# A change to a kernel

A Trainium2 kernel in raw Bass. Each change is traced through the code before it is run; then its result is given, and at the end why.

## The inputs

From the reference program:

~~~python
D_MODEL = 1024
BATCH = 1
SEQ = 256
DEPTH = 1
D_MIX = D_MODEL
ATTN_WIDTH = D_MIX // 2
CONV_WIDTH = D_MIX - ATTN_WIDTH
N_HEADS = 8
HEAD_DIM = ATTN_WIDTH // N_HEADS
CONV_KERNEL = 31
MOBA_BLOCK = 256
MOBA_TOPK = 3
Q_CHUNK = 64
ROPE_THETA = 10000.0
D_FF = -(-8 * D_MODEL // (3 * 256)) * 256
EPS = 1e-6
D_IN = 3 * ATTN_WIDTH + 2 * CONV_WIDTH
DEPTH_2 = 2
CHUNK = 64
HEAD_DIM_2 = 64
D_FF_2 = 2816
Q_BLOCK = 128
DSA_Q_BLOCK = 32
A_HEADS = D_MODEL // (4 * HEAD_DIM_2)
A_VDIM = 2 * HEAD_DIM_2
B_HEADS = D_MODEL // (2 * HEAD_DIM_2)
IDX_HEADS = 8
IDX_DIM = 32
TOPK_MAX = 256
C_HEADS = D_MODEL // HEAD_DIM_2
C_LEFT_CHUNKS = 8
MAX_REL = 256
REL_TABLE = MAX_REL + CHUNK
MIX_WIDTH = A_HEADS * A_VDIM + B_HEADS * HEAD_DIM_2
EVEN_SIZES = (2 * A_HEADS * HEAD_DIM_2, 2 * A_HEADS * HEAD_DIM_2, A_HEADS * A_VDIM,
              B_HEADS * HEAD_DIM_2, B_HEADS * HEAD_DIM_2, B_HEADS * HEAD_DIM_2,
              IDX_HEADS * IDX_DIM, IDX_DIM, IDX_HEADS)
def setup_inputs(seed=0):
    out = dict(first_inputs(seed))
    for name, value in second_inputs(seed + 1).items():
        if name != "x":
            out[name + "_2"] = value
    return out
def setup_inputs(seed=0):
    import zlib
    import numpy as np
    out = dict(_drawn_inputs(seed))
    spreads = {}
    factors = {'q_norm_g': 7.378,
     'k_norm_g': 6.8,
     'even_subln_2': 64.0,
     'odd_rel_bias_2': 4.661,
     'glu_b': 2.872,
     'conv_ln_g': 3.061,
     'norm2_g': 3.788,
     'norm_g_2': 3.266}
    for name, (base, spread) in spreads.items():
        noise = np.random.default_rng([zlib.crc32(name.encode()), seed]).standard_normal(out[name].shape)
        drawn = base * np.exp(spread * noise) if base else spread * noise
        out[name] = __import__('jax').numpy.asarray(drawn.astype(out[name].dtype))
    for name, factor in factors.items():
        out[name] = (out[name] * factor).astype(out[name].dtype)
    return out
~~~

## The kernel

This version passes the check below. Parts that the changes do not touch are left out, as marked.

~~~python
import math
from contextlib import ExitStack
import numpy as np
import concourse.bass as bass
from concourse import mybir
F32 = mybir.dt.float32
F32R = mybir.dt.float32r
ALU = mybir.AluOpType
ACT = mybir.ActivationFunctionType
AX = mybir.AxisListType
P = 128
S = 256
T = S // P
# ... lines 14 to 16 left out
UC = 256
UNIT = KT * UC
IC = (UC + 40) // 2
CHUNKS = FF // UC
HW = 512
# ... lines 22 to 24 left out
TAPS = 31
EPS = 1e-6
# ... lines 27 to 47 left out
def build(nc, a, out, phases):
    stack = ExitStack()
    with stack:
# ... lines 51 to 65 left out
        st = sb("st", [P, 160])
# ... lines 67 to 70 left out
        mean_w = sb("mean_w", [P, P])
# ... lines 72 to 75 left out
        psum = stack.enter_context(nc.psum_tensor("psum", [P, 8, 512], F32))
        bank = [psum[:, i, :] for i in range(8)]
# ... lines 78 to 110 left out
        for ph in phases:
            if ph["kind"] != "mix":
                continue
            if ph["which"] == "first":
                k, q, v = wv(6008, 4, S), wv(7032, 4, S), wv(8056, T, HW)
                V = dict(hpad=wv(2816, 4, S + TAPS - 1), acc=wv(3960, 4, S), sig=wv(0, 4, S), product=wv(4984, 2, 2, S), z=wv(2816, 4, S),
                         sq=g_row.rearrange("p (c s) -> p c s", c=4), inv=[wv(7032 + 512 * g, 512) for g in range(2)],
# ... lines 118 to 131 left out
                def row_scale(h, t):
                    at = root_at(2 * (h // 4) + 1) + 4 * t + h % 4
# ... lines 134 to 136 left out
            elif ph["which"] == "even":
# ... lines 138 to 155 left out
                at = 3 * HW
# ... lines 157 to 204 left out
        tap_added = sem("tap_added")
# ... lines 206 to 222 left out
        ms_ready = sem("ms_ready")
# ... lines 224 to 245 left out
        bank_free = [sem(f"bank_free{i}") for i in range(4)]
# ... lines 247 to 249 left out
        conv_ok = sem("conv_ok")
# ... lines 251 to 253 left out
        side_ok = sem("side_ok")
        setup_done = sem("setup_done")
        mean_ok = sem("mean_ok")
        cen_ok = sem("cen_ok")
        sq4_ok = sem("sq4_ok")
# ... lines 259 to 283 left out
        for ph in phases:
# ... lines 285 to 289 left out
            elif ph["kind"] == "mix":
# ... lines 291 to 293 left out
                n_rope += sum(u[3][0] in ("rope", "tail") for u in ph["units"])
                ph["left"] = []
                for j, u in enumerate(ph["units"]):
# ... lines 297 to 301 left out
                    ph["left"].append(uses[b])
# ... lines 303 to 313 left out
        for ph, following in zip(phases, phases[1:]):
# ... lines 315 to 334 left out
            return (pair_half, ph["half_at"][j]) if j in ph["half_at"] else (unit_used, ph["n0"] + j + 1)
        def rope_bank(r):
            return 6 + r % 2 if r < 4 else 2
        index_bank = (4, 5, 2, 3)
        def half_of(ph, i):
            g, kind, c = i // 4, i % 2, i % 4 // 2
# ... lines 341 to 353 stand in the diff
            def load(n, src, width=UC, by_rows=False, turn=0):
                if n >= RAWS:
                    sp.wait_ge(lo_done, n - RAWS + 1 + SLOTS * turn)
                sp.dma_start(raw_view(n, width, by_rows), src).then_inc(raw_in[n % RAWS], 16)
            for t in range(T):
                sp.dma_start(x_sb[:, t, :], a["x"][0, t * P:(t + 1) * P, :]).then_inc(x_in[t], 16)
            for ph in phases:
                n = ph["n0"]
                if ph["kind"] == "mix":
                    for w, c0, width, _ in ph["units"]:
# ... lines 364 to 373 left out
                elif ph["kind"] == "ffn":
# ... lines 375 to 386 left out
        def _(act):
# ... lines 388 to 398 left out
            def split_to(n):
                while cur[0] < min(n, N_UNITS):
                    split_hi(cur[0], widths.get(cur[0], UC))
                    cur[0] += 1
# ... lines 403 to 409 left out
            def square_mean(out, x, accum):
                nc.scalar.activation(out, x, ACT.Square, scale=D ** -0.5, accum_out=accum).then_inc(sq_done, 1)
                nx(sq_done)
            def edge_stats(ph, t, between=None):
# ... lines 414 to 416 left out
                if ph["take"] == "post":
                    for h in range(2):
# ... lines 419 to 421 left out
                        elif h:
                            act.wait_ge(yg_done, nx(yg_done, 2) - 1)
                        elif t == 0:
# ... lines 425 to 428 left out
                        square_mean(junk[:, t, h * 512:(h + 1) * 512], bank[i], st[:, 4 + i:5 + i])
# ... lines 430 to 463 left out
            def edge(ph):
                if ph["take"] == "input":
# ... lines 466 to 476 left out
                    nc.scalar.activation(tap_col, bank[3][:, 0:4 * TAPS], ACT.Copy).then_inc(params_ok, 1)
# ... lines 478 to 492 left out
            def ffn(ph):
# ... lines 494 to 515 left out
                def last_silu(t):
# ... lines 517 to 520 left out
                    ts = slice(t * UC, (t + 1) * UC)
# ... lines 522 to 547 left out
            def keep_rope(role, b):
# ... lines 549 to 554 left out
                elif role[0] != "tail":
                    src = src.rearrange("p (a s) -> p a s", a=2)
                nc.scalar.activation(role[2], src, ACT.Copy).then_inc(rope_kept, 1)
            def keep_unit(ph, j):
                act.wait_ge(*item_done(ph, j))
                b = ph["bank"][j]
                nc.scalar.activation(ph["units"][j][3][1], bank[b][:, :].rearrange("p (a s) -> p a s", a=2), ACT.Copy)\
                    .then_inc(bank_free[b], 1)
            def keep_pt(L, h):
                act.wait_ge(pt_done, L["h0"] + h + 1)
                if h >= 2:
                    act.wait_ge(o_done, L["h0"] + h - 1)
                nc.scalar.activation(pt_buf[:, h % 2, :], bank[5][:, 0:384], ACT.Copy).then_inc(pt_kept, 1)
# ... lines 568 to 575 left out
            def exps(L, h):
                act.wait_ge(nmax_ok, L["h0"] + h + 1)
                if h >= 2:
                    act.wait_ge(pt_done, L["h0"] + h - 1)
                for t, (lo, hi) in enumerate(((0, 128), (128, 384))):
                    c = 2 * h + t
                    nc.scalar.activation(p_buf[:, h % 2, lo:hi], s_buf[:, h % 2, lo:hi], ACT.Exp, scale=-1.0,
                                         bias=L["nmax"][:, c:c + 1], accum_out=L["sum"][:, c:c + 1]).then_inc(p_done, 1)
            def mix_first(ph):
# ... lines 585 to 587 left out
                def gate(j):
                    act.wait_ge(unit_used, n0 + j + 1)
                    b, i = ph["bank"][j], units[j][3][1]
                    for c in range(2):
                        ct = 2 * i + c
                        ins = nc.scalar.activation(V["sig"][:, ct, :], bank[b][:, c * S:(c + 1) * S], ACT.Sigmoid,
                                                   bias=p_col[:, GLU_B + 4 + ct:GLU_B + 5 + ct])
# ... lines 595 to 611 stand in the diff
                def square(j):
                    act.wait_ge(unit_used, n0 + j + 1)
                    r = seen.get(id(qsq_ok), 0)
                    if r:
                        act.wait_ge(qsq_read, r)
                    nc.scalar.activation(qsq, bank[ph["bank"][j]][:, :], ACT.Square).then_inc(qsq_ok, 1)
# ... lines 618 to 621 left out
                taps(2)
                split_to(5)
                taps(2)
                gate(2)
                taps(2)
                split_to(6)
                taps(2)
                split_to(7)
                taps(3)
                square(4)
                split_to(8)
                taps(2)
                split_to(9)
                square(5)
                taps(2)
                keep_rope(units[4][3], 7)
                taps(1)
                split_to(10)
                square(6)
                taps(2)
                keep_rope(units[5][3], 7)
                taps(1)
                split_to(11)
                keep_unit(ph, 7)
                exps(L, 0)
                act.wait_ge(lam_sum, 1)
                nc.scalar.activation(st[:, 22:24], st[:, 20:22], ACT.Exp).then_inc(lam_exp, 1)
                taps(2)
                exps(L, 1)
                keep_rope(units[6][3], 7)
                keep_pt(L, 0)
                taps(1)
                square(8)
                keep_pt(L, 1)
                taps(1)
                exps(L, 2)
                exps(L, 3)
# ... lines 659 to 687 stand in the diff
                    act.wait_ge(z_ok, g + 1)
                    for ct in range(2 * g, 2 * g + 2):
                        nc.scalar.activation(V["z"][:, ct, :], V["z"][:, ct, :], ACT.Silu, scale=p_col[:, LN_G + ct:LN_G + ct + 1],
                                             bias=p_col[:, LN_B + ct:LN_B + ct + 1]).then_inc(swish_ok, 1)
                    act.wait_ge(swish_ok, 2 * g + 2)
                    nc.scalar.activation(t_hi[:, 4 + 2 * g:6 + 2 * g, :], V["z"][:, 2 * g:2 * g + 2, :], ACT.Copy).then_inc(t_hi_ok, 1)
                split_to(ph["after"] + 1)
            def mix_even(ph):
# ... lines 696 to 705 left out
                def squares(g):
                    act.wait_ge(o_done, L["h0"] + 4 * g + 4)
                    for t in range(T):
                        for q in range(2):
                            i = 32 + 4 * g + 2 * t + q
                            nc.scalar.activation(V["oa1"][g][:, t, q * P:(q + 1) * P], L["o"](4 * g + 2 * q, t), ACT.Square, scale=P ** -0.5,
                                                 accum_out=st[:, i:i + 1]).then_inc(qsq_ok, 1)
# ... lines 713 to 720 left out
                keep_unit(ph, 4)
# ... lines 722 to 724 left out
                exps(L, 0)
                exps(L, 1)
# ... lines 727 to 729 left out
                exps(L, 2)
                exps(L, 3)
                kept(6)
                keep_unit(ph, 7)
                split_to(n0 + 12)
                keep_mixed(L, 1)
                exps(L, 4)
                exps(L, 5)
# ... lines 738 to 740 left out
                exps(L, 6)
                exps(L, 7)
# ... lines 743 to 747 left out
                keep_unit(ph, 10)
                squares(1)
                split_to(n0 + 15)
                exps(L, 8)
                exps(L, 9)
                group_hi(0, 6)
                keep_pt(L, 8)
                exps(L, 10)
                kept(11)
                keep_pt(L, 9)
                exps(L, 11)
                split_to(n0 + 16)
                kept(12)
                keep_pt(L, 10)
                split_to(n0 + 17)
                keep_unit(ph, 13)
                group_hi(1, 7)
                keep_pt(L, 11)
                exps(L, 12)
                exps(L, 13)
                keep_pt(L, 12)
# ... lines 769 to 789 left out
            def mix_odd(ph):
# ... lines 791 to 812 left out
                for j in range(1, 8):
# ... lines 814 to 823 left out
                    keep_pt(L, 2 * j - 2)
                    split_to(n0 + 10 + j)
                keep_pt(L, 13)
                exps(L, 14)
                exps(L, 15)
                split_to(n0 + 18)
                keep_pt(L, 14)
                keep_pt(L, 15)
                group_hi(3, 7, L)
                split_to(ph["after"] + 3)
            act.dma_start(g_line, phases[0]["g"].unsqueeze(0)).then_inc(line_in, 16)
# ... lines 835 to 837 left out
            for ph in phases:
                if ph["kind"] == "edge":
                    edge(ph)
                elif ph["kind"] == "ffn":
                    ffn(ph)
                elif ph["kind"] == "mix":
                    {"first": mix_first, "even": mix_even, "odd": mix_odd}[ph["which"]](ph)
        @block.gpsimd
        def _(pool):
# ... lines 847 to 851 left out
            nc.gpsimd.memset(mean_w[:, :], 1.0 / HW).then_inc(consts_set, 1)
            pool.wait_ge(consts_set, 2)
            def inv_root(v):
                pool.wait_ge(ms_ready, nx(ms_ready))
                nc.gpsimd.tensor_tensor(v, v, minus_half[:, 0:1].broadcast_to([P, v.shape[1]]), ALU.pow).then_inc(rstd_ready, 1)
            for t in range(T):
                inv_root(st[:, 2 + t:3 + t])
# ... lines 859 to 876 left out
            def scaled(L, h):
                pool.wait_ge(inverse_ok, h // 2 - 3)
                v = L["sum"][:, 2 * h:2 * h + 2]
# ... lines 880 to 882 left out
            for ph in phases:
                if ph.get("take") == "input":
                    pass
                elif ph["kind"] == "edge":
                    for t in range(T):
                        if ph["take"] == "post":
                            inv_root(st[:, 8 + t:9 + t])
                        if ph["g"] is not None:
                            inv_root(st[:, 2 + t:3 + t])
# ... lines 892 to 895 left out
                elif ph["kind"] == "mix" and ph["which"] == "first":
                    V = ph["views"]
                    added, built = [0], [0]
                    acc, product = V["acc"], V["product"]
                    def add(n):
                        for tap in range(added[0] + 1, added[0] + n + 1):
                            pool.wait_ge(tap_made, tap + 1)
                            if tap > 1:
                                pool.wait_ge(tap_added, tap - 1)
# ... lines 905 to 910 stand in the diff
                        added[0] += n
                    def build(n):
                        cols = tap_col.rearrange("p (k c) -> p k c", c=4)
                        for p in range(built[0], built[0] + n):
                            if p >= 2:
                                pool.wait_ge(piece_done, p - 1)
                            ct, lo, hi = PIECES[p]
                            shape = [P, hi - lo, P]
                            nc.gpsimd.tensor_tensor(V["diag"][:, 4 * (p % 2):4 * (p % 2) + hi - lo, :],
                                                    ident[:, :].unsqueeze(1).broadcast_to(shape),
                                                    cols[:, lo:hi, ct:ct + 1].broadcast_to(shape), ALU.mult).then_inc(diag_made, 1)
                        built[0] += n
                    def root(r):
                        inv_root(st[:, root_at(r):root_at(r) + 8])
                    pool.wait_ge(ident_in, 16)
                    pool.wait_ge(params_ok, 2)
                    pool.wait_ge(setup_done, 1)
                    build(2)
                    add(10)
                    root(0)
                    add(3)
# ... lines 932 to 944 stand in the diff
                    if posts:
                        pool.dma_start(g_row[:, :], posts[0]["row"].partition_broadcast(P)).then_inc(grow_in, 16)
                elif ph["kind"] == "mix" and ph["which"] == "even":
                    V, L, r0 = ph["views"], ph["views"]["L"], ph["r0"]
                    inv_root(st[:, 32:36])
                    inv_root(st[:, 36:40])
# ... lines 951 to 954 left out
                elif ph["kind"] == "mix":
# ... lines 956 to 967 left out
        def _(pe):
# ... lines 969 to 1006 left out
            def by_channels_second(n, b):
                wh, wl = w_cols(n)
                pe.wait_ge(hi_done, n + 1)
                for c in range(2):
                    o, cs = bank[b][:, c * S:(c + 1) * S], slice(c * P, (c + 1) * P)
# ... lines 1012 to 1039 left out
            def by_tokens_tile(n, b, t, width=UC, at=None):
# ... lines 1041 to 1043 left out
                at = t * UC if at is None else at
# ... lines 1045 to 1224 left out
            def first_four(ph, b0, b1, width=UC, then=None, ahead=2):
                n0 = ph["n0"]
                for j in range(4):
                    if ph["left"][j] > ph["bank"][0:j + 1].count(ph["bank"][j]):
                        pe.wait_ge(bank_free[ph["bank"][j]], ph["left"][j] - ph["bank"][0:j + 1].count(ph["bank"][j]))
# ... lines 1230 to 1296 left out
            def group_spread(L, lo, b):
                pe.wait_ge(sums_ok, nx(sums_ok))
                for pair in range(2):
                    for t in range(T):
                        for c in range(2):
                            at = 2 * (lo + 2 * pair + c) + t
                            mm = nc.tensor.matmul(bank[b][64 * c:64 * c + 64, pair * S + t * P:pair * S + (t + 1) * P],
                                                     L["sum"][:, at:at + 1].broadcast_to([P, 64]), ident[:, :], start=True, stop=True)
                mm.then_inc(sums_T, 1)
# ... lines 1306 to 1314 left out
            def mix_even(ph):
                V, n0, r0 = ph["views"], ph["n0"], ph["r0"]
                L, units, left = V["L"], ph["units"], ph["left"]
                lo0 = seen[id(t_lo_ok)]
                def tile(u, t):
                    b = ph["bank"][u]
                    if t == 0:
                        pe.wait_ge(bank_free[b], left[u] - 1)
                    first = [v for v in (u, u - 1) if v in ph["pairs"]]
                    if first:
                        mm = by_tokens_pair(n0 + first[0], b, u - first[0], ks=range(4 * t, 4 * t + 4))
                    else:
                        mm = by_tokens_tile(n0 + u, b, t)
                    if t:
                        mm.then_inc(*((pair_half, 1) if u in ph["pairs"] else (unit_used, 2 if first else 1)))
# ... lines 1330 to 1352 left out
                def mixed_out(pair):
                    if pair % 2 == 0:
                        u = (4, 7)[pair // 2]
                        pe.wait_ge(bank_free[ph["bank"][u]], left[u])
                    mixed_values(L, pair)
                def scores(h):
                    if h % 4 == 0:
                        pe.wait_ge(rope_kept, r0 + 4 + h // 2)
                    pair_scores(L, h)
                def turn(h):
                    head_turn(L, h)
                def values(h):
                    if h % 4 == 0:
                        u = (10, 13)[h // 4 - 2]
                        pe.wait_ge(bank_free[ph["bank"][u]], left[u])
                        pe.wait_ge(t_lo_ok, lo0 + h // 4 - 1)
                    at = h % 4 // 2 * S
                    pair_values(L, h, bank[4 + h // 4][:, at:at + S])
                def rows(u, t, rs=range(2)):
                    group_rows(ph, lo0, u, t, rs)
# ... lines 1373 to 1402 left out
                for u in (12, 13):
                    pe.wait_ge(bank_free[ph["bank"][u]], left[u])
# ... lines 1405 to 1427 left out
            def mix_odd(ph):
# ... lines 1429 to 1432 left out
                def half(i, between=None):
                    n, b, g, kind, c = half_of(ph, i)
                    pe.wait_ge(lo_done, n + 1)
                    if i < 3:
                        pe.wait_ge(bank_free[b], ph["left"][ph["bank"].index(b)])
# ... lines 1438 to 1440 left out
                def scores(h):
                    if h == 0:
                        pe.wait_ge(bank_free[3], ph["left"][3])
                    pe.wait_ge(qk_kept, h + 2)
                    pair_scores(L, h)
                def values(h):
                    if h >= 8 and h % 4 == 0:
                        pe.wait_ge(t_lo_ok, lo0 + h // 4 - 1)
                    at = h % 4 // 2 * S
                    pair_values(L, h, bank[6 + h // 4 % 2][:, at:at + S])
                def turn(h):
                    head_turn(L, h)
                def rows(u, t, rs=range(2), hs=range(2)):
                    group_rows(ph, lo0, u, t, rs, hs)
                for j in range(8):
                    half(2 * j, (lambda: turn(2 * j - 3)) if j >= 2 else None)
                    if j >= 1:
                        scores(2 * j - 2)
                    if j >= 2:
                        values(2 * j - 4)
# ... lines 1461 to 1469 left out
                scores(14)
                values(12)
# ... lines 1472 to 1477 left out
                values(14)
# ... lines 1479 to 1486 left out
            def mix_first(ph):
                V, n0, left = ph["views"], ph["n0"], ph["left"]
# ... lines 1489 to 1492 left out
                for j in range(2, 4):
                    if j == 2:
                        pe.wait_ge(params_ok, 2)
                    pe.wait_ge(bank_free[j - 2], left[j] - 1)
                    by_channels(n0 + j, ph["bank"][j])
                lo0 = seen[id(t_lo_ok)]
                def tile(u, t):
                    b = ph["bank"][u]
                    if t == 0:
                        pe.wait_ge(bank_free[b], left[u] - 1)
                    mm = by_tokens_tile(n0 + u, b, t)
                    if t:
                        mm.then_inc(unit_used, 1)
# ... lines 1506 to 1510 left out
                def scores(h):
                    pe.wait_ge(rope_kept, 2 if h < 4 else 4)
                    if h == 4:
                        pe.wait_ge(bank_free[0], left[8])
                    pair_scores(L, h)
                def turn(h):
                    head_turn(L, h)
                def values(h):
                    if h % 4 == 0:
                        u = (7, 9)[h // 4]
                        pe.wait_ge(bank_free[ph["bank"][u]], left[u])
                    at = h % 4 // 2 * S
                    pair_values(L, h, bank[6 + h // 4][:, at:at + S])
                def conv(p):
                    pe.wait_ge(diag_made, p + 1)
                    pe.wait_ge(bank_free[1], left[3])
                    if p == 0:
                        pe.wait_ge(nmax_ok, L["h0"] + 4)
                    ct, lo, hi = PIECES[p]
                    for tap in range(lo, hi):
                        mm = nc.tensor.matmul(bank[3][:, (ct - 2) * S:(ct - 1) * S], V["diag"][:, 4 * (p % 2) + tap - lo, :],
                                              V["hpad"][:, ct, tap:tap + S], start=tap == PE_TAPS[ct].start, stop=tap == TAPS - 1)
                    mm.then_inc(piece_done, 1)
# ... lines 1534 to 1546 stand in the diff
                        turn(0)
                    if i == 9:
                        turn(1)
                        scores(2)
                    if i == 10:
                        values(0)
# ... lines 1553 to 1587 stand in the diff
                pe.wait_ge(rstd_ready, ph["rstd"])
                for t in range(T):
                    mm = nc.tensor.matmul(bank[5][:, t * P:(t + 1) * P], st[:, 10 + t:11 + t].broadcast_to([P, P]), ident[:, :],
                                          start=True, stop=True)
                mm.then_inc(spread_ok, 1)
                rows(1, 0, (1,))
# ... lines 1594 to 1601 left out
            for ph in phases:
                if ph["kind"] == "edge":
                    edge(ph)
                elif ph["kind"] == "ffn":
                    ffn(ph)
                elif ph["kind"] == "mix":
                    {"first": mix_first, "even": mix_even, "odd": mix_odd}[ph["which"]](ph)
        @block.vector
        def _(dve):
# ... lines 1611 to 1622 left out
            def split_lo(n, width=UC, turn=0):
                dve.wait_ge(hi_done, n + 1 + turn * SLOTS)
                w = KT * width
                nc.vector.tensor_tensor(w_lo[:, n % SLOTS, 0:w], raw[:, n % RAWS, 0:w], w_hi[:, n % SLOTS, 0:w].bitcast(F32),
                                        ALU.subtract).then_inc(lo_done, 1)
            def split_to(n):
                while cur[0] < min(n, N_UNITS):
                    split_lo(cur[0], widths.get(cur[0], UC))
                    cur[0] += 1
            def split_pieces(n, pieces):
                for i in pieces:
                    dve.wait_ge(hi_done, n + 1)
                    at = slice(i * UNIT // 4, (i + 1) * UNIT // 4)
                    ins = nc.vector.tensor_tensor(w_lo[:, n % SLOTS, at], raw[:, n % RAWS, at], w_hi[:, n % SLOTS, at].bitcast(F32), ALU.subtract)
# ... lines 1637 to 1639 left out
            def edge_x(ph, t, between=None, late=None, early=None):
# ... lines 1641 to 1648 left out
                elif not ending:
                    dve.wait_ge(unit_used, ph["after"])
                def post_gain(h):
                    hv = slice(h * 512, (h + 1) * 512)
                    nc.vector.scalar_tensor_tensor(out=yg[:, t, hv], in0=bank[2 * t + h], scalar=ph["scale"],
                                                   in1=g_row[:, hv], op0=ALU.mult, op1=ALU.mult).then_inc(yg_done, 1)
                if take == "add":
                    for h in range(2):
                        hv = slice(h * 512, (h + 1) * 512)
                        nc.vector.tensor_tensor(x_sb[:, t, hv], bank[2 * t + h], x_sb[:, t, hv], ALU.add).then_inc(x_ready, 1)
                    nx(x_ready, 2)
                elif take == "post":
# ... lines 1661 to 1665 left out
                    nc.vector.tensor_scalar(st[:, 8 + t:9 + t], st[:, 4 + 2 * t:5 + 2 * t], st[:, 5 + 2 * t:6 + 2 * t], EPS,
                                            ALU.add, ALU.add).then_inc(ms_ready, 1)
# ... lines 1668 to 1685 left out
                nc.vector.tensor_scalar(st[:, 2 + t:3 + t], st[:, 12 + 2 * t:13 + 2 * t], st[:, 13 + 2 * t:14 + 2 * t], EPS,
                                        ALU.add, ALU.add).then_inc(ms_ready, 1)
# ... lines 1688 to 1696 left out
            def edge_turned(ph, t):
                if ph["g"] is None:
                    return
                for half in range(2):
                    dve.wait_ge(t_hi_ok, nx(t_hi_ok))
                    ks, ts = slice(4 * half, 4 * half + 4), slice(t * P, (t + 1) * P)
                    nc.vector.tensor_tensor(t_lo[:, ks, ts], bank[ph["xb"][t] + half].rearrange("p (k s) -> p k s", k=4),
                                            t_hi[:, ks, ts].bitcast(F32), ALU.subtract).then_inc(t_lo_ok, 1)
            def input_edge(ph):
                def mean_square(t):
# ... lines 1707 to 1711 left out
                    nc.vector.tensor_scalar(st[:, 2 + t:3 + t], st[:, 12 + 2 * t:13 + 2 * t], st[:, 13 + 2 * t:14 + 2 * t], EPS,
                                            ALU.add, ALU.add).then_inc(ms_ready, 1)
# ... lines 1714 to 1717 left out
                def turned(t, half):
# ... lines 1719 to 1723 left out
                    nc.vector.tensor_tensor(t_lo[:, ks, ts], bank[ph["xb"][t] + half].rearrange("p (k s) -> p k s", k=4),
                                            t_hi[:, ks, ts].bitcast(F32), ALU.subtract).then_inc(t_lo_ok, 1)
# ... lines 1726 to 1741 left out
                nc.vector.tensor_tensor(w_lo[:, 0, h], raw[:, 0, h], w_hi[:, 0, h].bitcast(F32), ALU.subtract).then_inc(half_lo, 1)
# ... lines 1743 to 1745 left out
            def edge(ph):
                if ph["take"] == "input":
# ... lines 1748 to 1751 left out
                    nc.vector.tensor_tensor(w_lo[:, 0, h], raw[:, 0, h], w_hi[:, 0, h].bitcast(F32), ALU.subtract).then_inc(lo_done, 1)
# ... lines 1753 to 1773 left out
            def ffn(ph):
# ... lines 1775 to 1796 left out
                def last_lo(t):
                    dve.wait_ge(prodhi_done, c0 + CHUNKS + t)
                    nc.vector.tensor_tensor(tile_of(f_lo[:, 0, :], t), bank[4 + t][:, 0:S].rearrange("p (c s) -> p c s", c=2),
                                            tile_of(f_hi[:, 0, :], t).bitcast(F32), ALU.subtract).then_inc(prodlo_done, 1)
# ... lines 1801 to 1805 left out
                def first_lo(c):
                    dve.wait_ge(prodhi_done, c0 + 1 + c)
                    nc.vector.tensor_tensor(f_lo[:, c, :], bank[4 + 2 * c][:, :], f_hi[:, c, :].bitcast(F32), ALU.subtract).then_inc(prodlo_done, 1)
# ... lines 1809 to 1828 left out
            def rope_parts(ph, j, tab):
                _, _, width, role = ph["units"][j]
# ... lines 1831 to 1838 left out
                at = UC if role[0] == "tail" else 0
# ... lines 1840 to 1849 left out
                nc.vector.tensor_tensor(s_[:, :, :, hd:dim], x[:, :, :, 0:hd], sin[:, :, :, hd:dim], ALU.mult)\
                    .then_inc(bank_free[b], 1)
                dve.wait_ge(bank_free[b], ph["left"][j])
                return r, c_, s_, qr[:, r % 2, :, :].rearrange("p t (h d) -> p t h d", d=dim)
            def rope_unit(ph, j, tab):
# ... lines 1855 to 1858 left out
                if role[0] == "tail":
                    four = [P, T, 4, role[1]]
                    nc.vector.tensor_tensor(dst[:, :, 0:4, :], c_.broadcast_to(four), s_.broadcast_to(four), ALU.add).then_inc(roped, 1)
# ... lines 1862 to 1877 left out
            def scaled(L, h):
                dve.wait_ge(p_done, 2 * (L["h0"] + h + 1))
                v = L["sum"][:, 2 * h:2 * h + 2]
# ... lines 1881 to 1884 left out
            def sums(L, h, n):
                dve.wait_ge(p_done, 2 * (L["h0"] + h + n))
                v = L["sum"][:, 2 * h:2 * (h + n)]
                nc.vector.reciprocal(v, v).then_inc(inverse_ok, 1)
            def mix_first(ph):
                V, n0 = ph["views"], ph["n0"]
                L = V["L"]
                link(nc.vector.memset(V["hpad"][:, :, 0:TAPS - 1], 0.0))
                at, last, parts = [0], {}, {}
                roots = seen[id(rstd_ready)]
                dve.wait_ge(setup_in[2], 16 * 2)
                def taps(n):
                    for tap, ct in DVE_TAPS[at[0]:at[0] + n]:
                        src, w = V["hpad"][:, ct, tap:tap + S], tap_col[:, 4 * tap + ct:4 * tap + ct + 1]
                        acc = bank[2][:, ct // 2 * S:(ct // 2 + 1) * S]
                        final = (tap + 1, ct) not in DVE_TAPS
                        if tap == 0:
                            ins = nc.vector.tensor_scalar(acc, src, w, p_col[:, DW_B + ct:DW_B + ct + 1], ALU.mult, ALU.add)
                        else:
                            dve.wait_ge(dve_step, last[ct])
                            ins = nc.vector.scalar_tensor_tensor(out=V["acc"][:, ct, :] if final else acc, in0=src, scalar=w, in1=acc,
                                                                 op0=ALU.mult, op1=ALU.add)
                        if final:
                            ins.then_inc(conv_ok, 1)
                        else:
                            last[ct] = step(ins)
                    at[0] += n
                def glu(j):
                    b, i = ph["bank"][j], ph["units"][j][3][1]
                    dve.wait_ge(unit_used, n0 + j + 1)
                    dve.wait_ge(bank_free[b - 1], ph["left"][j - 1])
                    for c in range(2):
                        ct = 2 * i + c
                        ins = nc.vector.scalar_tensor_tensor(
                            out=V["hpad"][:, ct, TAPS - 1:TAPS - 1 + S], in0=bank[b][:, c * S:(c + 1) * S],
                            scalar=p_col[:, GLU_B + ct:GLU_B + ct + 1], in1=V["sig"][:, ct, :], op0=ALU.add, op1=ALU.mult)
                        ins.then_inc(bank_free[b] if c else glu_ok, 1)
                    dve.wait_ge(bank_free[b], ph["left"][j])
                def mean_square(r):
                    dve.wait_ge(qsq_ok, r + 1)
                    nx(qsq_ok)
                    s8 = st[:, root_at(r):root_at(r) + 8]
                    nc.vector.tensor_reduce(s8, qsq.rearrange("p (a d) -> p a d", d=64), AX.X, ALU.add).then_inc(qsq_read, 1)
                    dve.wait_ge(qsq_read, r + 1)
                    nc.vector.tensor_scalar(s8, s8, 1.0 / 64, EPS, ALU.mult, ALU.add).then_inc(ms_ready, 1)
# ... lines 1930 to 1934 left out
                def rope_end(j):
# ... lines 1936 to 1940 left out
                        return
                    dve.wait_ge(rstd_ready, roots + r + 1)
                    per = st[:, root_at(r):root_at(r) + 8].rearrange("p (t h) -> p t h", t=T).unsqueeze(3).broadcast_to([P, T, 4, 64])
                    nc.vector.tensor_tensor(dst, c_, per, ALU.mult).then_inc(roped, 1)
                def rooted_maxima(h):
                    dve.wait_ge(rstd_ready, roots + 2 * (h // 4) + 2)
# ... lines 1947 to 1958 stand in the diff
                rope_sum(4)
                rope_end(4)
                split_to(8)
                mean_square(1)
                rope_begin(5)
                rope_end(5)
                taps(3)
# ... lines 1966 to 1969 left out
                taps(2)
                rooted_maxima(0)
                rope_end(6)
                rooted_maxima(1)
                taps(5)
                split_to(10)
                taps(3)
                rooted_maxima(2)
                rooted_maxima(3)
                taps(2)
                mean_square(3)
                rope_begin(8)
                taps(2)
# ... lines 1983 to 2016 stand in the diff
                split_to(13)
                for g in range(2):
                    cs = slice(4 + 2 * g, 6 + 2 * g)
                    dve.wait_ge(t_hi_ok, nx(t_hi_ok))
                    nc.vector.tensor_tensor(t_lo[:, cs, :], V["z"][:, 2 * g:2 * g + 2, :], t_hi[:, cs, :].bitcast(F32), ALU.subtract)\
                        .then_inc(t_lo_ok, 1)
# ... lines 2023 to 2032 left out
            def take_eight(V):
                for t, (lo, hi) in enumerate(tiles):
                    ins = nc.vector.max(out=st[:, 144 + 8 * t:152 + 8 * t], in_=V["sel"][:, lo:hi])
                link(ins)
                for t, (lo, hi) in enumerate(tiles):
                    ins = nc.vector.match_replace(out=V["sel"][:, lo:hi], in_to_replace=st[:, 144 + 8 * t:152 + 8 * t],
                                                  in_values=V["sel"][:, lo:hi], imm_value=TAKEN)
                link(ins)
            def group_sums(L, lo):
                dve.wait_ge(p_done, 2 * (L["h0"] + lo + 4))
                v = L["sum"][:, 2 * lo:2 * lo + 8]
                nc.vector.reciprocal(v, v).then_inc(sums_ok, 1)
# ... lines 2045 to 2048 left out
            def group_lo(g, b):
                dve.wait_ge(t_hi_ok, nx(t_hi_ok))
                if g < 2:
                    nc.vector.tensor_tensor(f_lo[:, g, :], bank[b][:, :], f_hi[:, g, :].bitcast(F32), ALU.subtract).then_inc(t_lo_ok, 1)
                else:
                    ks = slice(2 * g, 2 * g + 2)
                    nc.vector.tensor_tensor(t_lo[:, ks, :], bank[b].rearrange("p (a s) -> p a s", a=2), t_hi[:, ks, :].bitcast(F32),
                                            ALU.subtract).then_inc(t_lo_ok, 1)
            def mix_even(ph):
# ... lines 2058 to 2060 left out
                def rope_of(u):
                    role = ph["units"][u][3]
                    dve.wait_ge(*item_done(ph, u))
                    one = lambda t: rope[:, t, 0:128].unsqueeze(1).broadcast_to([P, 2, 128])
                    rope_unit(ph, u, rope[:, :, 128:192] if role[1] == 32 else one(role[3]))
                def take(n):
                    for _ in range(n):
                        take_eight(V)
                def mixed(pair):
                    dve.wait_ge(p_done, 2 * (L["h0"] + 2 * pair + 2))
                    first, second = (L["sum"][:, 4 * pair + 2 * c:4 * pair + 2 * c + 2] for c in range(2))
                    link(nc.vector.reciprocal(second, second))
                    link(nc.vector.scalar_tensor_tensor(out=second, in0=first, scalar=st[:, 24:25], in1=second, op0=ALU.mult, op1=ALU.mult))
# ... lines 2074 to 2077 left out
                def firsts(g):
                    rs = L["sum"][:, 8 * g:8 * g + 8].rearrange("p (q c t) -> p q c t", c=2, t=T)[:, :, 0, :]
                    return rs, st[:, 32 + 4 * g:36 + 4 * g].rearrange("p (t q) -> p q t", t=T)
                def head_norm(g):
# ... lines 2082 to 2086 left out
                    v = st[:, 32 + 4 * g:36 + 4 * g]
                    nc.vector.tensor_scalar(v, v, EPS, None, ALU.add).then_inc(ms_ready, 1)
                def head_scale(g):
# ... lines 2090 to 2092 left out
                    link(nc.vector.scalar_tensor_tensor(out=oa[g], in0=bank[6 + g].rearrange("p (a d) -> p a d", d=P), scalar=1.0 - LAMBDA_INIT,
                                                        in1=st[:, 32 + 4 * g:36 + 4 * g].unsqueeze(2).broadcast_to([P, 4, P]),
                                                        op0=ALU.mult, op1=ALU.mult))
                    nc.vector.tensor_tensor(oa[g], oa[g], subln[:, :].unsqueeze(1).broadcast_to([P, 4, P]), ALU.mult).then_inc(o_ready, 1)
# ... lines 2097 to 2217 left out
            nc.vector.memset(st[:, 102:103], 0.0).then_inc(prod_done, 1)
# ... lines 2219 to 2276 left out
~~~

## The check

Each version is built for the chip and then run in the instruction-level simulator with its race detector on. The run must end, and the outputs must be finite and agree with the reference within bounds. A version can fail by a data race, a semaphore race, a deadlock, NaN or inf, wrong values, a read of memory that it has not written, or a refusal by the build. The simulator fills memory that was never written with NaN and refuses most reads of bytes that still belong to an earlier tile.

## Change 1, to the kernel above

~~~diff
--- before.py
+++ after.py
@@ -341,13 +341,13 @@
             return ph["n0"] + 4 + 2 * g + kind, i % 3, g, kind, c
         ACT_CT, ACT_PE, DVE_PE = 1, 3, 2
         SINGLES = 11
-        PE_TAPS = {ACT_PE: range(20, TAPS), DVE_PE: range(27, TAPS)}
+        ACT_TAPS = {ACT_CT: TAPS, ACT_PE: 23}
+        PRODUCTS = SINGLES + ACT_TAPS[ACT_PE]
+        PE_TAPS = {ACT_PE: range(23, TAPS), DVE_PE: range(27, TAPS)}
         PIECES = [(ct, tap, min(tap + 4, TAPS)) for ct in (ACT_PE, DVE_PE) for tap in range(PE_TAPS[ct].start, TAPS, 4)]
-        DVE_TAPS = [(tap, 0) for tap in range(11)]
-        for n in (3, 2, 5, 3, 2, 2, 9, 5, 3, 5, 8):
-            for i in range(n):
-                ct = 0 if i % 2 else 2
-                DVE_TAPS.append((sum(c == ct for _, c in DVE_TAPS), ct))
+        DVE_TAPS = []
+        for ct in map(int, "00000000000" "2022" "202" "20" "20202" "202" "20" "20" "2" "20202" "20" "2020" "02020202020202"):
+            DVE_TAPS.append((sum(c == ct for _, c in DVE_TAPS), ct))
         block = stack.enter_context(nc.Block())
         @block.sync
         def _(sp):
@@ -595,17 +595,17 @@
                     ins.then_inc(bank_free[b], 1)
                 def taps(n):
                     for tap in range(made[0], made[0] + n):
+                        if tap > 2:
+                            act.wait_ge(tap_added, tap - 2)
                         for i, ct in enumerate((ACT_CT, ACT_PE)):
                             at = tap - i * SINGLES
-                            if at < 0:
+                            if not 0 <= at < ACT_TAPS[ct]:
                                 continue
                             src, w = V["hpad"][:, ct, at:at + S], tap_col[:, 4 * at + ct:4 * at + ct + 1]
                             if at == 0:
                                 act.wait_ge(bank_free[1], ph["left"][1 + 2 * i])
                                 ins = nc.scalar.activation(V["acc"][:, ct, :], src, ACT.Identity, scale=w, bias=p_col[:, DW_B + ct:DW_B + ct + 1])
                             else:
-                                if tap > 2 and i == 0:
-                                    act.wait_ge(tap_added, tap - 2)
                                 ins = nc.scalar.activation(V["product"][:, tap % 2, i, :], src, ACT.Copy, scale=w)
                         ins.then_inc(tap_made, 1)
                     made[0] += n
@@ -659,29 +659,32 @@
                 taps(1)
                 keep_pt(L, 2)
                 taps(2)
-                keep_unit(ph, 9)
                 keep_rope(units[8][3], 7)
                 keep_pt(L, 3)
-                taps(3)
+                keep_unit(ph, 9)
+                taps(1)
                 exps(L, 4)
                 exps(L, 5)
+                taps(1)
+                keep_pt(L, 4)
+                exps(L, 6)
                 keep_sums(1, V["inv"][0])
-                keep_pt(L, 4)
-                taps(1)
+                keep_pt(L, 5)
+                exps(L, 7)
                 group_hi(0, 6, scaled=True)
                 taps(1)
-                exps(L, 6)
-                keep_pt(L, 5)
-                exps(L, 7)
                 keep_pt(L, 6)
+                taps(1)
                 keep_pt(L, 7)
-                split_to(12)
+                taps(4)
                 keep_sums(5, V["inv"][1])
                 group_hi(1, 7, scaled=True)
-                split_to(13)
-                act.wait_ge(cen_ok, 1)
-                nc.scalar.activation(V["sq"], V["acc"], ACT.Square).then_inc(sq4_ok, 1)
-                act.wait_ge(sq4_ok, 1)
+                split_to(12)
+                for g in range(2):
+                    act.wait_ge(cen_ok, g + 1)
+                    cts = slice(2 * g, 2 * g + 2)
+                    nc.scalar.activation(V["sq"][:, cts, :], V["acc"][:, cts, :], ACT.Square).then_inc(sq4_ok, 1)
+                act.wait_ge(sq4_ok, 2)
                 nc.scalar.activation(st[:, 150:151], st[:, 20:21], ACT.Silu)
                 split_to(14)
                 for g in range(2):
@@ -905,6 +908,9 @@
                             if tap <= SINGLES:
                                 nc.gpsimd.tensor_tensor(acc[:, ACT_CT, :], acc[:, ACT_CT, :], product[:, tap % 2, 0, :], ALU.add)\
                                     .then_inc(tap_added, 1)
+                            elif tap >= TAPS:
+                                nc.gpsimd.tensor_tensor(acc[:, ACT_PE, :], acc[:, ACT_PE, :], product[:, tap % 2, 1, :], ALU.add)\
+                                    .then_inc(tap_added, 1)
                             else:
                                 nc.gpsimd.tensor_tensor(acc[:, 1::2, :], acc[:, 1::2, :], product[:, tap % 2, :, :], ALU.add)\
                                     .then_inc(tap_added, 1)
@@ -932,13 +938,11 @@
                     root(1)
                     add(3)
                     root(2)
+                    add(6)
+                    root(3)
+                    add(4)
+                    build(1)
                     add(7)
-                    root(3)
-                    add(3)
-                    build(1)
-                    add(1)
-                    build(1)
-                    add(3)
                     pool.wait_ge(rope_T, 4)
                     pool.dma_start(g_pre[:, :], pres[0]["g"].partition_broadcast(P)).then_inc(gpre_in, 16)
                     inv_root(st[:, 10:12])
@@ -1534,13 +1538,10 @@
                 def rows(u, t, rs=range(2)):
                     group_rows(ph, lo0, u, t, rs)
                 turned_after = {4: 4, 6: 5, 8: 6, 11: 8}
-                for i in range(16):
-                    if i < 12:
-                        tile(4 + i // 2, i % 2)
+                for i in range(12):
+                    tile(4 + i // 2, i % 2)
                     if i in turned_after:
                         turned(turned_after[i])
-                    if i >= 12:
-                        conv(i - 12)
                     if i == 7:
                         scores(0)
                     if i == 8:
@@ -1553,35 +1554,39 @@
                         turn(2)
                     if i == 11:
                         turn(3)
-                    if i == 12:
-                        values(2)
-                        scores(4)
-                    if i == 13:
-                        pe.wait_ge(bank_free[1], left[9])
-                        group_spread(L, 0, 1)
-                        turn(4)
-                    if i == 14:
-                        scores(6)
-                        turn(5)
-                    if i == 15:
-                        values(4)
-                        turn(6)
+                scores(4)
+                values(2)
+                conv(0)
+                scores(6)
+                turn(4)
+                pe.wait_ge(bank_free[1], left[9])
+                group_spread(L, 0, 1)
+                turn(5)
+                conv(1)
+                values(4)
+                turn(6)
+                conv(2)
+                turn(7)
                 pe.wait_ge(nmax_ok, L["h0"] + 8)
                 rows(0, 0, (0,))
-                turn(7)
-                rows(0, 0, (1,))
                 values(6)
                 group_spread(L, 4, 5)
-                pe.wait_ge(conv_ok, 2)
-                pe.wait_ge(side_ok, 1)
-                for ct in range(4):
-                    mm = nc.tensor.matmul(bank[4][:, 0:S], mean_w[:, :], V["acc"][:, ct, :], start=ct == 0, stop=ct == 3)
+                rows(0, 0, (1,))
+                for ct in (1, 0, 2, 3):
+                    if ct == 1:
+                        pe.wait_ge(tap_added, TAPS - 1)
+                    elif ct == 0:
+                        pe.wait_ge(conv_ok, 1)
+                    elif ct == 2:
+                        pe.wait_ge(side_ok, 1)
+                    mm = nc.tensor.matmul(bank[4][:, 0:S], mean_w[:, :], V["acc"][:, ct, :], start=ct == 1, stop=ct == 3)
                 mm.then_inc(mean_ok, 1)
                 rows(0, 1)
-                pe.wait_ge(sq4_ok, 1)
                 for t in range(T):
                     for ct in range(4):
-                        mm = nc.tensor.matmul(bank[4][:, S + t:S + t + 1], V["sq"][:, ct, t * P:(t + 1) * P], mean_w[:, 0:1],
+                        if t == 0 and ct % 2 == 0:
+                            pe.wait_ge(sq4_ok, ct // 2 + 1)
+                        mm = nc.tensor.matmul(bank[5][:, S + t:S + t + 1], V["sq"][:, ct, t * P:(t + 1) * P], mean_w[:, 0:1],
                                               start=ct == 0, stop=ct == 3)
                 mm.then_inc(var_ok, 1)
                 rows(1, 0, (0,))
@@ -1947,12 +1952,13 @@
                     maxima(L, h)
                 dve.wait_ge(params_ok, 2)
                 glu(1)
+                taps(4)
                 split_to(4)
-                taps(2)
                 split_to(5)
-                taps(9)
+                taps(7)
                 split_to(6)
                 glu(3)
+                taps(4)
                 split_to(7)
                 mean_square(0)
                 rope_begin(4)
@@ -1983,34 +1989,37 @@
                 rope_end(8)
                 group_sums(L, 0)
                 split_to(11)
-                taps(9)
+                taps(1)
                 rooted_maxima(4)
                 rooted_maxima(5)
                 taps(5)
+                rooted_maxima(6)
+                rooted_maxima(7)
+                taps(2)
                 group_scale(L, 4, 6, V["inv"][0])
                 taps(3)
-                rooted_maxima(6)
-                rooted_maxima(7)
+                group_sums(L, 4)
+                taps(1)
                 group_lo(0, 6)
-                taps(5)
-                group_sums(L, 4)
-                taps(8)
+                taps(14)
                 dve.wait_ge(conv_ok, 2)
                 dve.wait_ge(piece_done, len(PIECES))
-                dve.wait_ge(tap_added, TAPS - 1)
+                dve.wait_ge(tap_added, PRODUCTS - 1)
                 nc.vector.tensor_tensor(V["acc"][:, 2:4, :], bank[3][:, :].rearrange("p (a s) -> p a s", a=2), V["acc"][:, 2:4, :], ALU.add)\
                     .then_inc(side_ok, 1)
                 group_scale(L, 8, 7, V["inv"][1])
                 dve.wait_ge(mean_ok, 1)
-                nc.vector.tensor_tensor(V["acc"], V["acc"], bank[4][:, 0:S].unsqueeze(1).broadcast_to([P, 4, S]), ALU.subtract)\
-                    .then_inc(cen_ok, 1)
+                for g in range(2):
+                    cts = slice(2 * g, 2 * g + 2)
+                    nc.vector.tensor_tensor(V["acc"][:, cts, :], V["acc"][:, cts, :], bank[4][:, 0:S].unsqueeze(1).broadcast_to([P, 2, S]), ALU.subtract)\
+                        .then_inc(cen_ok, 1)
                 group_lo(1, 7)
                 split_to(12)
                 dve.wait_ge(var_ok, 1)
-                nc.vector.tensor_scalar(st[:, 10:12], bank[4][:, S:S + T], EPS, None, ALU.add).then_inc(ms_ready, 1)
+                nc.vector.tensor_scalar(st[:, 10:12], bank[5][:, S:S + T], EPS, None, ALU.add).then_inc(ms_ready, 1)
                 nx(rstd_ready, 5)
                 dve.wait_ge(spread_ok, 1)
-                dve.wait_ge(cen_ok, 1)
+                dve.wait_ge(cen_ok, 2)
                 for g in range(2):
                     nc.vector.tensor_tensor(V["z"][:, 2 * g:2 * g + 2, :], V["acc"][:, 2 * g:2 * g + 2, :],
                                             bank[5][:, 0:S].unsqueeze(1).broadcast_to([P, 2, S]), ALU.mult).then_inc(z_ok, 1)
~~~

### Trace

1. Hunks in order.
- H1: `ACT_TAPS = {1: 31, 3: 23}`, `PRODUCTS` 34, `PE_TAPS[3]` starts at 23, `DVE_TAPS` comes from a string.
- H2: ACT `taps` waits `tap_added` once per tap and skips `at` out of range.
- H3: ACT reorders `exps`, `keep_*`, `taps`, drops `split_to(13)`, squares `sq` in two halves (`cen_ok`, `sq4_ok`).
- H4: Pool `add` gets a branch for `tap >= TAPS` (`acc[:, 3]`, `product[:, tap % 2, 1]`).
- H5: Pool `add`/`build` counts.
- H6, H7: PE unrolls the tail, three `conv`, mean matmuls in order 1,0,2,3 into bank 4, variance moved to bank 5.
- H8, H9: DVE tap counts, `PRODUCTS - 1`, centring in halves, variance read from bank 5.

2. Counts. `PIECES` = (3,23,27), (3,27,31), (2,27,31): three, and `conv(0..2)` are issued, with `build(2)` + `build(1)`.
ACT taps: the printed unchanged calls give 2+2+2+2+3+2+2+1+2+1+2+1+1 = 23. The hunk gives 1+2+1+1+1+1+4 = 11. Total 34 = `PRODUCTS`, so `tap_made` ends at 34. Channel 3 runs at = 0..22 for taps 11..33, PE covers 23..30.
Pool: 10+3+3+6+4+7 = 33, taps 1..33; the last waits `tap_made >= 34`, met. `tap_added` ends at 33 = `PRODUCTS - 1`.
String: zeros 11+1+1+1+2+1+1+1+0+2+1+2+7 = 31; twos 3+2+1+3+2+1+1+1+3+1+2+7 = 27. Both match the old totals, 58 entries.
DVE calls: 4+7+4 = 15, the hunk's tail 1+5+2+3+1+14 = 26, printed middle 3+2+5+3+2+2 = 17; sum 58. The old sum 11+17+30 = 58 agrees, so lines 1966 to 1969 add none.
Entry 12 is the first of channel 2 and falls after `glu(3)`, which ends in a wait on `bank_free`. The last two entries are "0" then "2", both final, so `conv_ok` 1 is channel 0 and 2 is channel 2.

3. Product buffer. At tap 31, ACT skips i=0 (at 31) and writes `product[:, 1, 1]` after `tap_added >= 29`; add 29 was the last reader of slot 1. Tap 33 waits 31. Pool at tap 31 takes the new branch and reads only index 1. At tap 11, `acc[:, 3]` is written by ACT; Pool first touches it at tap 12 after `tap_made >= 13`. No gap.

4. Deadlock among PE, Pool, ACT, DVE? ACT reaches `keep_pt(L, 4)` after tap 27 (23+1+2+1+1 = 28 taps made). PE issues `conv(0)`, `scores(6)`, `turn(4)`, needing `exps(L, 4)`, issued after tap 26. `build(1)` follows add 26 (needs `tap_made` 27) and waits `piece_done >= 1`. ACT tap 28 waits add 26, tap 29 waits add 27, after `build(1)`; `conv(0)` depends on none of them. `conv(2)` needs `diag_made >= 3`: available. `keep_sums(1, ...)` needs `group_spread(L, 0, 1)`, before `turn(5)`; `keep_pt(L, 5)` follows it. ACT `group_hi(0)` needs DVE `group_scale(L, 4, 6)`, after `rooted_maxima(6), (7)`, which need `scores(6)`; PE issued that early. DVE `group_sums(L, 4)` needs `p_done` through `exps(L, 7)`, placed before `group_hi(0)`. `side_ok` needs `tap_added` 33, so ACT `taps(4)`, which precede `keep_sums(5)`. PE `group_spread(L, 4, 5)` precedes the mean matmuls, so DVE `group_scale(L, 8, ...)` is not blocked. `split_to(14)` covers unit 12 and 13 after the squares; `rows(0, 1)` precedes the squares' consumer on PE, and which unit it needs lies in left-out lines. No cycle shows in the printed lines.

5. `scores(4)` before `values(2)`, `scores(6)` before `turn(4)`. The score bank and its waits lie in `pair_scores`, left out. On ACT `exps(L, 6)` waits `pt_done >= h0+5`, given by `turn(4)`; `keep_pt(L, 6)` waits `o_done >= h0+5` from `values(4)`. Met.

6. Mean matmuls. ct=1 reads `acc[:, 1]` after `tap_added >= 30`; add 30 is its last writer, later adds touch only `acc[:, 3]`. ct=0 after `conv_ok >= 1`. ct=2, 3 after `side_ok`, which follows `conv_ok` 2, `piece_done` 3, `tap_added` 33. `start=ct == 1` marks the first issued. Bank 4's earlier user is in left-out lines; `rows(0, 0, ...)` sits between as before, and `rows` banks are not printed.

7. Centring. Both halves follow `mean_ok`. Half 1 of `acc` was written by the `side_ok` instruction on DVE; `mean_ok` follows `side_ok` through PE, so the order holds. ACT squares half g after `cen_ok >= g+1`. PE reads `sq` ct 0,1 after `sq4_ok >= 1`, ct 2,3 after 2. With bank 4 still being read by the second subtraction at `sq4_ok` 1, the variance in bank 4 would collide; it now goes to bank 5.

8. Variance into bank 5: who used bank 5 last? PE `group_spread(L, 4, 5)` writes columns 0..511 and increments `sums_T`. ACT `keep_sums(5, V["inv"][1])` reads it; its body is left out. The variance matmul writes `bank[5][:, 256:258]` after `sq4_ok >= 1`. `sq4_ok` is incremented by the ACT Square, issued after `keep_sums(5)`. The Trainium skill, "PSUM — Partial Sum Buffer", states that the ScalarE queue is strict FIFO and that engine-attached increments fire on completion; it does not state that a later completion covers an earlier instruction, so an explicit chain is sought. DVE issues `group_scale(L, 8, 7, V["inv"][1])` before the subtraction that increments `cen_ok`; it reads `inv[1]`, which `keep_sums(5)` produces from bank 5, and must wait for that copy. Chain: keep_sums completes, DVE wait, `cen_ok`, Square, `sq4_ok`, PE. The wait itself is in left-out lines; the positions are unchanged from the old code.
`keep_pt(L, 7)` reads bank 5 before `values(6)` consumes `pt_buf`, earlier still.

9. After the variance. t=0 group finishes before t=1's `start` clears the bank's bits; data in column 256 stays. DVE reads `bank[5][:, 256:258]` after `var_ok`, increments `ms_ready`; Pool `inv_root(st[:, 10:12])` gives `rstd_ready`; PE's spread into `bank[5][:, 0:256]` waits `rstd_ready >= ph["rstd"]`, so it follows the DVE read. The `z` multiply waits `spread_ok` and `cen_ok >= 2`. `z` aliases `hpad` at 2816: PE `conv` and ACT taps are complete through `side_ok`.

10. Banks 3 and 1. `conv(0)` writes bank 3 after `nmax_ok >= h0+4`; `scores(6)` follows it. If scores 4 to 7 used bank 3 they would clash, but the old order also interleaved `scores(6)` between `conv(2)` and `conv(3)`, and `scores(4)` waits `bank_free[0]`, pointing at bank 0. `conv(2)` starts a group in bank 3 only after channel 3's group has stopped at `conv(1)`, so the cleared bits hurt no open sum. `build(1)` writes `diag` slot 0 after `piece_done >= 1`.
`scores(6)` now follows `scores(4)` closely; reuse of the score bank rests on waits in `pair_scores`, not printed.

11. Weighing. Counts all agree, and no printed line gives a certain fault. The riskiest new access is the variance matmul into bank 5 after `keep_sums(5)`; `pe.wait_ge(sq4_ok, ct // 2 + 1)` closes it by way of `cen_ok`. Remaining risk lies in the earlier `scores(6)` and the deferred `split_to(13)`, whose deciding lines are left out. Forecast: the version passes.

Verdict before the run: it passes the check (chance of passing: 66 in 100).

### Result

The version passed the check. It also gave the right result on a Trainium2 chip.

## Why change 1 passed

A near version failed with a data race:

~~~text
PsumBankConflict: PSUM bank conflict (core 0): PE WRITE(psum) and the earlier DVE READ(psum) both use PSUM bank 4, partitions 0-31, and nothing orders them: the earlier instruction is DVE instruction #168 and engine PE is only synchronized with DVE instructions through #167.
Prior Instruction I-8680 : DVE TensorTensor out=[dt.float32@ws_set+4472:[[10128, 128], [1, 512]]] in=[dt.float32@ws_set+4472:[[10128, 128], [1, 512]], dt.float32@psum_set+2048:[[4096, 128], [0, 2], [1, 256]]] op=AluOpType.subtract  update:S[cen_ok]++1
[cut]
~~~

From that version to this one:

~~~diff
--- before.py
+++ after.py
@@ -1587,5 +1587,5 @@
                         if t == 0 and ct % 2 == 0:
                             pe.wait_ge(sq4_ok, ct // 2 + 1)
-                        mm = nc.tensor.matmul(bank[4][:, S + t:S + t + 1], V["sq"][:, ct, t * P:(t + 1) * P], mean_w[:, 0:1],
+                        mm = nc.tensor.matmul(bank[5][:, S + t:S + t + 1], V["sq"][:, ct, t * P:(t + 1) * P], mean_w[:, 0:1],
                                               start=ct == 0, stop=ct == 3)
                 mm.then_inc(var_ok, 1)
@@ -2017,5 +2017,5 @@
                 split_to(12)
                 dve.wait_ge(var_ok, 1)
-                nc.vector.tensor_scalar(st[:, 10:12], bank[4][:, S:S + T], EPS, None, ALU.add).then_inc(ms_ready, 1)
+                nc.vector.tensor_scalar(st[:, 10:12], bank[5][:, S:S + T], EPS, None, ALU.add).then_inc(ms_ready, 1)
                 nx(rstd_ready, 5)
                 dve.wait_ge(spread_ok, 1)
~~~

The tightest place is the PSUM bank of the variance matmuls. The change splits the centring into two DVE subtractions, both reading `bank[4][:, 0:S]`, and lets PE start the variance at `pe.wait_ge(sq4_ok, ct // 2 + 1)`. The value 1 follows the first Square, which waits only `cen_ok >= 1`. Nothing orders PE after the second subtraction until `ct` 2.

The near version wrote `bank[4][:, S + t:S + t + 1]` there. The message names the earlier access: I-8680, a DVE subtract at `ws_set+4472`, which is `acc` at 3960 plus 2·256, the second half. PE was synchronized with DVE only through #167, likely the first half. The PE write is cut from the message; it is likely the `t` 0, `ct` 0 matmul. Columns 256 and 0 to 255 are disjoint, but the deciding rule, from the Trainium skill, "PSUM — Partial Sum Buffer", is that two engines on one bank and quadrant collide whatever the address; the message applies the same rule.

In the original kernel bank 4 was safe: one subtraction covered all four channels, so `sq4_ok` 1 followed its whole read. This version keeps it right by writing and reading `bank[5]`. The near version on a chip: not run.

The trace in hindsight. The forecast was right. Step 7 decided it: the second subtraction still reads bank 4 at `sq4_ok` 1, which is the read the near version's message names. The totals 34, 33, 58, 31 and 27 hold on recount; Steps 4, 5, 6, 8 and 10 rested on left-out bodies (`pair_scores`, `keep_sums`, `group_scale`, `group_rows`). The pass settles those doubts for the detector: bank 5 after `keep_sums(5)`, the earlier `scores(6)`, the dropped `split_to(13)`.

To carry over. When one PSUM-reading instruction is split in halves and the consumer waits on the first half only, check every later write to that bank against the second half's read; disjoint columns of one bank and quadrant do not separate two engines.
